# A change to a kernel

A Trainium2 kernel in Tile for eight cores. Each change is traced through the code before it is run; then its result is given, and at the end why.

## The inputs

From the reference program:

~~~python
D_MODEL = 1024
BATCH = 1
SEQ = 1024
DEPTH = 1
CTX_LEN = 256
GRID_W = 64
MIX_WIDTH = D_MODEL
POOL_WIDTH = MIX_WIDTH // 2
POOL_GROUPS = 4
POOL_GROUP_W = POOL_WIDTH // POOL_GROUPS
POOL_WINDOWS = (2, 4, 8, 16)
GLA_WIDTH = MIX_WIDTH - POOL_WIDTH
GLA_HEADS = 4
GLA_DV = GLA_WIDTH // GLA_HEADS
GLA_DK = GLA_DV // 2
GLA_QK = GLA_HEADS * GLA_DK
GATE_RANK = 16
GATE_NORM = 16.0
CHUNK = 32
N_EXPERTS = 16
N_GROUPS = 4
EXPERTS_PER_GROUP = N_EXPERTS // N_GROUPS
TOP_K = 2
D_EXPERT = D_MODEL // 2
MOE_BLOCK = 128
N_MOD = 6
EPS = 1e-6
IN_SPLITS = (POOL_WIDTH, POOL_WIDTH + GLA_QK, POOL_WIDTH + 2 * GLA_QK,
             POOL_WIDTH + 2 * GLA_QK + GLA_WIDTH, POOL_WIDTH + 2 * GLA_QK + 2 * GLA_WIDTH)
IN_WIDTH = IN_SPLITS[-1] + 2 * GATE_RANK
kernel_name = "hybrid_pool_gla_moe_prefix_dit"
_drawn_inputs = setup_float32
def setup_float32(seed: int = 0) -> dict:
    key = jax.random.key(0)
    ks = jax.random.split(key, 22)
    nrm = lambda kk, shape, scale: scale * jax.random.normal(kk, shape, jnp.float32)
    return {
        "x": nrm(ks[0], (BATCH, SEQ, D_MODEL), 1.0),
        "c": nrm(ks[1], (BATCH, D_MODEL), 1.0),
        "ctx": nrm(ks[2], (BATCH, CTX_LEN, D_MODEL), 1.0),
        "c_ctx": nrm(ks[3], (D_MODEL,), 1.0),
        "w_mod": nrm(ks[4], (DEPTH, D_MODEL, N_MOD * D_MODEL), 0.5 * D_MODEL ** -0.5),
        "b_mod": nrm(ks[5], (DEPTH, N_MOD * D_MODEL), 0.02),
        "norm1": 1.0 + nrm(ks[6], (DEPTH, D_MODEL), 0.05),
        "norm2": 1.0 + nrm(ks[7], (DEPTH, D_MODEL), 0.05),
        "w_in": nrm(ks[8], (DEPTH, D_MODEL, IN_WIDTH), D_MODEL ** -0.5),
        "w_gk2": nrm(ks[9], (DEPTH, 2, GATE_RANK, GLA_QK), GATE_RANK ** -0.5),
        "b_gk": nrm(ks[10], (DEPTH, 2, GLA_QK), 0.5),
        "w_pool": nrm(ks[11], (DEPTH, POOL_GROUPS, POOL_GROUP_W, POOL_GROUP_W), POOL_GROUP_W ** -0.5),
        "pool_scale": 1.0 + nrm(ks[12], (DEPTH, POOL_WIDTH), 0.1),
        "gla_gain": 1.0 + nrm(ks[13], (DEPTH, GLA_DV), 0.05),
        "w_out": nrm(ks[14], (DEPTH, MIX_WIDTH, D_MODEL), MIX_WIDTH ** -0.5),
        "w_router": nrm(ks[15], (D_MODEL, N_EXPERTS), D_MODEL ** -0.5),
        "router_bias": nrm(ks[16], (N_EXPERTS,), 0.01),
        "w1": nrm(ks[17], (DEPTH, N_EXPERTS, D_MODEL, D_EXPERT), D_MODEL ** -0.5),
        "w3": nrm(ks[18], (DEPTH, N_EXPERTS, D_MODEL, D_EXPERT), D_MODEL ** -0.5),
        "w2": nrm(ks[19], (DEPTH, N_EXPERTS, D_EXPERT, D_MODEL), D_EXPERT ** -0.5),
        "norm_f": 1.0 + nrm(ks[20], (D_MODEL,), 0.05),
    }
def setup_float32(seed=0):
    import zlib
    import numpy as np
    out = dict(_drawn_inputs(seed))
    spreads = {}
    factors = {'ctx': 4.025, 'c_ctx': 4.714, 'gla_gain': 3.256}
    for name, (base, spread) in spreads.items():
        noise = np.random.default_rng([zlib.crc32(name.encode()), seed]).standard_normal(out[name].shape)
        drawn = base * np.exp(spread * noise) if base else spread * noise
        out[name] = __import__('jax').numpy.asarray(drawn.astype(out[name].dtype))
    for name, factor in factors.items():
        out[name] = (out[name] * factor).astype(out[name].dtype)
    return out
def setup_inputs():
    return {k: jnp.asarray(v).astype(jnp.bfloat16) for k, v in setup_float32(0).items()}
~~~

## The kernel

This version passes the check below. Parts that the changes do not touch are left out, as marked.

~~~python
import numpy as np
import ml_dtypes
from concourse import mybir, bass
from concourse.libnrt import PhysicalAddress, get_dma_mask_from_physical, logical_to_physical_core_id
ALL = ("core_a", "core_b", "hbm")
GRP = [list(range(8))]
BF = mybir.dt.bfloat16
F32 = mybir.dt.float32
I32 = mybir.dt.int32
ENG = (mybir.EngineType.PE, mybir.EngineType.Activation, mybir.EngineType.DVE, mybir.EngineType.Pool, mybir.EngineType.SP)
OP = mybir.AluOpType
AF = mybir.ActivationFunctionType
AX = mybir.AxisListType
CAP = 40
GROUPS = ((0, 16), (16, 16), (32, 8))
NJ = len(GROUPS)
WINDOWS = (2, 4, 8, 16)
BIG = 1e30
def input_shard_spec():
    return {
        "x": (None, ALL, None),
        "ctx": (None, ALL, None),
        "c": (None, ALL),
        "c_ctx": (ALL,),
        "w_mod": (None, ALL, None),
    }
def _box(n, w):
    m = np.zeros((n, n))
    for i in range(n):
        lo, hi = max(i - w // 2, 0), min(i + w - w // 2, n)
        m[lo:hi, i] = 1.0 / (hi - lo)
    return m
def _tables():
    t = np.arange(128)
    s = t[:, None]
    i = t[None, :]
    ident = np.eye(128)
    kt = np.zeros((128, 2, 4, 128))
    qt = np.zeros((128, 2, 128))
    for d in range(2):
        cum = (s <= i) if d == 0 else (s >= i)
        for c in range(4):
            ref = (t <= 32 * c + 15) if d == 0 else (t >= 32 * c + 16)
            kk = ref[:, None].astype(float) - cum
            valid = (t < 32 * (c + 1)) if d == 0 else (t >= 32 * c)
            kt[:, d, c, :] = kk * valid[None, :]
            cols = slice(32 * c, 32 * c + 32)
            qt[:, d, cols] = cum[:, cols].astype(float) - ref[:, None]
    kst = np.stack([(s > i), (s < i)], 1).astype(float)
    mask = np.stack([(s <= i), (s >= i)], 1).astype(float)
    iota = np.tile(1.0 + np.arange(CAP)[None, :], (128, 1)).astype(float)
# ... lines 52 to 56 left out
    p = np.arange(128)
    for g, w in enumerate(WINDOWS):
        rm, cm = _box(16, w), _box(64, w)
        for a in range(8):
# ... lines 61 to 63 left out
        cols[:, g, :] = np.kron(np.eye(2), cm)
    cols[:, 4, 0:64] = (p[:, None] % 64 == np.arange(64)[None, :])
    bf = ml_dtypes.bfloat16
    return early.astype(bf), late.astype(bf), rows.reshape(8, 128, -1).astype(bf), cols.reshape(128, -1).astype(bf)
def kernel(tc, ins, outs):
    nc = tc.nc
    V, A, T, G, S = nc.vector, nc.scalar, nc.tensor, nc.gpsimd, nc.sync
# ... lines 71 to 75 left out
    cols_d = nc.inline_tensor(cols_np, name="cols_tab")
    def bc(ap, shape):
        return ap.to_broadcast(shape)
    def after(load, inst):
        tc.add_manual_dep(load.ins, inst.ins.name,
                          mybir.DependencyInfo(mybir.DependencyClass.Sync, mybir.DependencyReason.DATA),
                          reason="load issue order")
    NS = 2 * CAP
    with tc.sbuf_pool(name="rx", bufs=1) as rx, tc.sbuf_pool(name="sb", bufs=1) as sb, \
            tc.sbuf_pool(name="wk", bufs=1) as wk, tc.psum_pool(name="ps", bufs=8) as ps, tc.manual_schedule():
        def bank(shape, dt=F32, name="bank"):
            return ps.tile(shape, dt, tag="b", name=name)
        def warmup(n):
            w = bank([128, 256], name="wb")
            for _ in range(n):
                T.matmul(w[:], ident, early[:], start=True, stop=True)
        def sload(dst, src, eng=None):
            return (eng or S).dma_start(out=dst, in_=src)
        m1g = rx.tile([128, 8, 32], F32, name="m1g")
        m2g = rx.tile([128, 8, 32], F32, name="m2g")
        kvr = rx.tile([128, 8, 2, 2, 33], BF, name="kvr")
        snr = rx.tile([128, 8, 2, 32], BF, name="snr")
        ug = rx.tile([128, 8, 512], BF, name="ug")
        xrecv = [rx.tile([128, 8, 4 * NS], BF, name=f"xrecv{i}") for i in range(2)]
        yrt = [[rx.tile([8 * n, 1024], BF, name=f"yrecv{i}{c0}") for c0, n in GROUPS] for i in range(2)]
        warm = sb.tile([1, 2], F32, name="warm")
        V.memset(warm[:], 0.0)
        def preload(func, src=None):
            A.activation(warm[:, 1:2], warm[:, 0:1] if src is None else src, func)
        preload(AF.Tanh)
        cp = sb.tile([2, 128], BF, name="cp")
        sload(cp[0:1, :], ins["c"][:, :])
        sload(cp[1:2, :], ins["c_ctx"][:].rearrange("(o p) -> o p", o=1), A)
        wm1 = sb.tile([128, 2048], BF, tag="wm1", name="wm1")
        sload(wm1[:], ins["w_mod"][0, :, 0:2048])
        early = sb.tile([128, 256], BF, name="early")
        sload(early[:], early_d[:, :], A)
        xt = sb.tile([128, 1024], BF, name="xt")
        sload(xt[:], ins["x"][0, :, :])
        ct = sb.tile([32, 1024], BF, name="ct")
        sload(ct[:], ins["ctx"][0, :, :], A)
        ident = early[:, 0:128]
        ones = early[:, 128:256]
        vp = sb.tile([69, 128], BF, name="vp")
        sload(vp[0:48, :], ins["b_mod"][0, :].rearrange("(a p) -> a p", p=128), G)
        sload(vp[48:56, :], ins["norm1"][0, :].rearrange("(a p) -> a p", p=128), G)
        winQK = sb.tile([128, 8, 512], BF, tag="W0", name="winQK")
        def load_win(lo, hi, tag, nm):
            t = winQK[:, :, lo - 512:hi - 512] if tag == "W0" else sb.tile([128, 8, hi - lo], BF, tag=tag, name="win" + nm)
            return t, sload(t[:], ins["w_in"][0, :, lo:hi].rearrange("(k p) f -> p k f", p=128))
        sload(vp[56:64, :], ins["norm2"][0, :].rearrange("(a p) -> a p", p=128))
        sload(vp[64:68, :], ins["pool_scale"][0, :].rearrange("(a p) -> a p", p=128))
        sload(vp[68:69, :], ins["gla_gain"][:, :])
        winR, _ = load_win(2048, 2080, "WR", "R")
        w2g = sb.tile([33, 512], BF, name="w2g")
        V.memset(w2g[:], 0.0)
        sload(w2g[0:16, 0:256], ins["w_gk2"][0, 0, :, :])
        sload(w2g[16:32, 256:512], ins["w_gk2"][0, 1, :, :])
        sload(w2g[32:33, :], ins["b_gk"][:, :, :].rearrange("o n k -> o (n k)"), G)
        late = sb.tile([128, late_np.shape[1]], BF, name="late")
        KST = late[:, 0:256].rearrange("p (d f) -> p d f", d=2)
        KT = late[:, 256:1280].rearrange("p (d f) -> p d f", d=2)
        QT = late[:, 1280:1536].rearrange("p (d f) -> p d f", d=2)
        MASK = late[:, 1536:1792].rearrange("p (d f) -> p d f", d=2)
        TRI = KST[:, 1, :]
        IOTA = late[:, 1792:1792 + CAP]
        mhalf = sb.tile([128, 4], F32, name="mhalf")
        V.memset(mhalf[:], -0.5)
        onesf = sb.tile([128, 128], F32, name="onesf")
        V.memset(onesf[:], 1.0)
        ss = sb.tile([128, 1], F32, name="ss")
        ssc = sb.tile([32, 1], F32, name="ssc")
        rT = sb.tile([33, 160], BF, name="rT")
        V.memset(rT[32:33, :], 1.0)
        rp = sb.tile([128, 8], F32, name="rp")
        V.memset(rp[:], -BIG)
        w4 = sb.tile([128, 4], F32, name="w4")
        for g in range(4):
            V.memset(w4[:, g:g + 1], 4.0 - g)
        gates = {}
        wm2 = sb.tile([128, 4096], BF, tag="wm2", name="wm2")
        rowt = sb.tile([128, 64], BF, name="rowt")
        colt = sb.tile([128, 5, 128], BF, name="colt")
        wpool = sb.tile([128, 4, 128], BF, name="wpool")
        wr = sb.tile([128, 8, 16], BF, name="wr")
        rbias = sb.tile([128, 16], BF, name="rbias")
        wouth = [sb.tile([128, 4, 1024], BF, tag=f"og{i}", name=f"wout{i}") for i in range(2)]
        normfb = sb.tile([128, 1024], BF, name="normfb")
        pid = S.partition_id()
        gates["m1"] = sload(rowt[:], rows_d[bass.ds(pid, 1), :, :].rearrange("o p f -> (o p) f"))
        winK, _ = load_win(768, 1024, "W0", "K")
        winV, _ = load_win(1024, 1536, "W1", "V")
        sload(late[:, 0:256], late_d[:, 0:256])
        sload(colt[:], cols_d[:, :].rearrange("p (g f) -> p g f", g=5))
        winU, _ = load_win(0, 512, "W2", "U")
        winQ, _ = load_win(512, 768, "W0", "Q")
        sload(late[:, 256:], late_d[:, 256:])
        sload(rbias[:], ins["router_bias"][:].rearrange("(o e) -> o e", o=1).to_broadcast([128, 16]))
        sload(wm2[:], ins["w_mod"][0, :, 2048:6144])
        winG, gates["kv"] = load_win(1536, 2048, "W3", "G")
        gates["sn"] = sload(wpool[:], ins["w_pool"][0, :, :, :].rearrange("g c d -> c g d"))
        sload(wr[:], ins["w_router"][:, :].rearrange("(k p) f -> p k f", p=128))
        for half in range(2):
            for q in range(2):
                r0 = half * 512 + q * 256
                sload(wouth[half][:, q * 2:q * 2 + 2, :], ins["w_out"][0, r0:r0 + 256, :].rearrange("(k p) f -> p k f", p=128))
        with tc.collective(replica_groups=GRP, sems=7 + 2 * NJ,
                           shared_outs=[m1g[:], m2g[:], kvr[:], snr[:], ug[:], xrecv[0][:], xrecv[1][:],
                                        *[y[:] for ys in yrt for y in ys]]) as cc:
            free = list(cc.sems)
            def gather(dst, src_, pat, mode):
                r = free.pop(0)
                inc = cc.remote_dma_broadcast_einops(dst, src_, remote_sem=r, **{mode: pat})
                cc.wait_inc(r, inc, acquire=[dst])
            th0 = wk.tile([2, 128], F32, name="th0")
            A.activation(th0[:], cp[:], AF.Tanh, scale=0.5)
            preload(AF.Softplus, th0[0:1, 0:1])
            cs = wk.tile([2, 128], F32, name="cs")
            V.scalar_tensor_tensor(cs[:], th0[:], 1.0, cp[:], OP.add, OP.mult)
            csb = wk.tile([2, 128], BF, name="csb")
            V.tensor_scalar(csb[:], cs[:], 0.5, None, OP.mult)
            pc = bank([128, 2], F32)
            T.matmul(pc[:], csb[:], ident[0:2, 0:2], start=True, stop=True)
            cT = sb.tile([128, 2], BF, name="cT")
# ... lines 200 to 203 left out
            m1 = sb.tile([128, 32], F32, name="m1")
# ... lines 205 to 207 left out
            def rstd_of(ss, n, width, nm):
                p = ss.shape[0]
                m = wk.tile([p, width], F32, name=nm + "_m")
                V.tensor_scalar(m[:], ss, 1.0 / n, 1e-6, OP.mult, OP.add)
                r = sb.tile([p, width], F32, name=nm)
                G.tensor_tensor(r[:], m[:], mhalf[0:p, 0:width], OP.pow)
                return r
            junk = wk.tile([128, 1024], BF, tag="junk", name="junk")
            A.activation(junk[:], xt[:], AF.Square, accum_out=ss[:, 0:1])
            rsx = rstd_of(ss[:, 0:1], 1024.0, 1, "rsx")
            junk2 = wk.tile([32, 1024], BF, tag="junk2", name="junk2")
            A.activation(junk2[:], ct[:], AF.Square, accum_out=ssc[:])
            rsc = rstd_of(ssc[:], 1024.0, 1, "rsc")
            xn = sb.tile([128, 1024], BF, tag="xn", name="xn")
            V.tensor_scalar(xn[:], xt[:], rsx[:, 0:1], None, OP.mult)
            pv = bank([128, 69], F32)
            T.matmul(pv[:], vp[:], ident[0:69, 0:69], start=True, stop=True)
            vT = sb.tile([128, 69], F32, name="vT")
            V.tensor_copy(vT[:], pv[:])
            bm, n1T, n2T, psT = vT[:, 0:48], vT[:, 48:56], vT[:, 56:64], vT[:, 64:68]
            gT5 = sb.tile([128, 1], F32, name="gT5")
            V.tensor_scalar(gT5[:], vT[:, 68:69], 0.5, None, OP.mult)
            cn = sb.tile([32, 1024], BF, tag="cn", name="cn")
            V.tensor_scalar(cn[:], ct[:], rsc[0:32, 0:1], None, OP.mult)
            warmup(10)
            px = [bank([128, 4, 128], BF, name=f"px{i}") for i in range(2)]
# ... lines 234 to 242 left out
            m1r = wk.tile([128, 16, 2], F32, name="m1r")
            V.tensor_reduce(m1r[:].rearrange("p a b -> p (a b)"), m1g[:].rearrange("p r f -> p f r"), AX.X, OP.add)
            mA = sb.tile([128, 8, 2], F32, name="mA")
            mB = sb.tile([128, 8, 2], F32, name="mB")
            b1 = bc(bm[:, 0:16].rearrange("p (a o) -> p a o", o=1), [128, 16, 2])
            n1p = wk.tile([128, 8, 2], F32, name="n1p")
            V.scalar_tensor_tensor(n1p[:], b1[:, 8:16, :], 1.0, bc(n1T.rearrange("p (a o) -> p a o", o=1), [128, 8, 2]), OP.add, OP.mult)
            V.tensor_tensor(mA[:], m1r[:, 8:16, :], bc(n1T.rearrange("p (a o) -> p a o", o=1), [128, 8, 2]), OP.mult)
            V.tensor_tensor(mA[:], mA[:], n1p[:], OP.add)
            V.tensor_tensor(mB[:], m1r[:, 0:8, :], b1[:, 0:8, :], OP.add)
            hcf = wk.tile([128, 8, 32], F32, tag="junk2", name="hcf")
            V.tensor_tensor(hcf[:], pcx[:], bc(mA[:, :, 1:2], [128, 8, 32]), OP.mult)
            hc_ = sb.tile([128, 8, 32], BF, name="hc_")
            G.tensor_tensor(hc_[:], hcf[:], bc(mB[:, :, 1:2], [128, 8, 32]), OP.add)
            hx = []
            for k in range(8):
                h = sb.tile([128, 128], BF, name=f"hx{k}")
                pk_ = px[k % 2][:, k // 2, 0:128]
                if k % 2 == 0:
                    V.tensor_scalar(h[:], pk_, mA[:, k, 0:1], mB[:, k, 0:1], OP.mult, OP.add)
                else:
                    A.activation(h[:], pk_, AF.Identity, bias=mB[:, k, 0:1], scale=mA[:, k, 0:1])
                hx.append(h)
            xT = sb.tile([128, 8, 128], BF, name="xT")
            pr = bank([32, 160])
# ... lines 268 to 283 left out
            kvs = sb.tile([128, 8, 2, 2, 33], BF, name="kvs")
            kvw = kvs[:].rearrange("p (a q) x d c -> p x d a q c", a=2)
            spx = sb.tile([128, 512], BF, name="spx")
            spc = sb.tile([32, 512], BF, name="spc")
# ... lines 288 to 290 left out
            rowm = sb.tile([128, 64, 64], BF, tag="rowm", name="rowm")
            for g in range(4):
                G.tensor_tensor(rowm[:, g * 16:g * 16 + 16, :], bc(colt[:, 4:5, 0:64], [128, 16, 64]),
                                bc(rowt[:, g * 16:g * 16 + 16].rearrange("p (a o) -> p a o", o=1), [128, 16, 64]), OP.mult)
            pvx = [bank([128, 256], name=f"pvx{i}") for i in range(2)]
            vx = [sb.tile([128, 256], BF, name=f"vx{i}") for i in range(2)]
            pe = [bank([n, 2, 256], name=f"pe{n}") for n in (128, 32)]
            for x_, (sp, n) in enumerate(((spx, 128), (spc, 32))):
                for d in range(2):
                    T.matmul(pe[x_][:, d, :], KST[0:n, d, 0:n], sp[:, d * 256:(d + 1) * 256], start=True, stop=True)
            ptot = bank([128, 2, 4])
            for x_, (sp, n) in enumerate(((spx, 128), (spc, 32))):
                for c4 in range(4):
                    T.matmul(ptot[:, x_, c4:c4 + 1], sp[:, c4 * 128:(c4 + 1) * 128], ones[0:n, 0:1], start=True, stop=True)
# ... lines 305 to 307 left out
            kvcT = sb.tile([128, 6, 32], BF, name="kvcT")
# ... lines 309 to 314 left out
            vc = sb.tile([32, 512], BF, name="vc")
            khc = wk.tile([32, 2, 256], BF, tag="kh1", name="khc")
# ... lines 317 to 319 left out
            for x_, n in enumerate((128, 32)):
                ek = wk.tile([n, 2, 256], BF, tag=("ea0", "ek1")[x_], name=f"ek{x_}")
                A.activation(ek[:], pe[x_][:], AF.Exp, scale=-1.0 / 16.0)
                eks.append(ek)
            for x_ in range(2):
                A.activation(kvw[:, x_, :, :, :, 32],
                             bc(ptot[:, x_, :].rearrange("p (d a o) -> p d a o", d=2, o=1), [128, 2, 2, 4]), AF.Exp, scale=-1.0 / 16.0)
            V.tensor_copy(vx[0][:], pvx[0][:])
            khx = wk.tile([128, 2, 256], BF, tag="ea1", name="khx")
            V.tensor_tensor(khx[:], eks[0][:], bc(pkx[:].rearrange("p (o f) -> p o f", o=1), [128, 2, 256]), OP.mult)
            V.tensor_tensor(khc[:], eks[1][:], bc(pkt[:, 0:2, :].rearrange("p (o a) f -> p o (a f)", o=1), [32, 2, 256]), OP.mult)
            A.copy(vc[:], pkt[:, 2:6, :].rearrange("p a f -> p (a f)"))
            A.copy(vx[1][:], pvx[1][:])
            def vsl(h):
                return vx[h // 2][:, (h % 2) * 128:(h % 2) * 128 + 128]
            def state(x_, a):
                pk = bank([128, 2, 128], name="pk")
                for d in range(2):
                    for par in range(2):
                        h = a * 2 + par
                        kh_ = (khx, khc)[x_]
                        T.matmul(pk[64 * par:64 * par + 64, d, :], kh_[:, d, h * 64:h * 64 + 64],
                                 vsl(h) if x_ == 0 else vc[:, h * 128:(h + 1) * 128], start=True, stop=True)
                dst = kvs[:, a * 4:a * 4 + 4, x_, :, 0:32].rearrange("p q d c -> p d q c")
                sr = pk[:].rearrange("p d (q c) -> p d q c", c=32)
                return V.tensor_copy(dst, sr) if a == 0 else A.copy(dst, sr)
# ... lines 346 to 349 left out
            negi = sb.tile([128, 128], BF, name="negi")
            V.tensor_scalar(negi[:], ident, -1.0, None, OP.mult)
            pu = bank([128, 512])
            for k in range(8):
                T.matmul(pu[:], hx[k][:], winU[:, k, :], start=(k == 0), stop=(k == 7))
            u = sb.tile([128, 512], BF, name="u")
# ... lines 356 to 361 left out
            qT = sb.tile([128, 2, 128], BF, name="qT")
            kT = sb.tile([128, 2, 128], BF, name="kT")
            A.activation(qT[:], pqk[:, 0:2, :], AF.Copy, scale=0.125)
            A.copy(kT[:], pqk[:, 2:4, :])
            V.tensor_copy(xT[:], pxr[:])
            kts, qts, eas = [], [], []
            for c4 in range(4):
# ... lines 369 to 374 left out
                ea = wk.tile([128, 4, 128], BF, name=f"ea{c4}")
                eb = wk.tile([128, 2, 128], BF, name=f"eb{c4}")
                A.activation(ea[:], pa[:].rearrange("p (c f) -> p c f", c=4), AF.Exp, scale=-1.0 / 16.0)
                A.activation(eb[:], pb[:].rearrange("p (c f) -> p c f", c=2), AF.Exp, scale=-1.0 / 16.0)
                eas.append((ea, eb))
            def keys(c4, eng):
                pair = c4 % 2
                ea, eb = eas[c4]
                kt = sb.tile([128, 4, 128], BF, tag=f"kt{c4}", name=f"kt{c4}")
                qt = sb.tile([128, 2, 128], BF, name=f"qt{c4}")
                eng.tensor_tensor(kt[:], ea[:], bc(kT[:, pair:pair + 1, :], [128, 4, 128]), OP.mult)
                eng.tensor_tensor(qt[:], eb[:], bc(qT[:, pair:pair + 1, :], [128, 2, 128]), OP.mult)
                kts.append(kt)
                qts.append(qt)
            pm2 = bank([128, 32])
            for c in range(32):
                T.matmul(pm2[:, c:c + 1], wm2[:, c * 128:(c + 1) * 128], cT[:, 0:1], start=True, stop=True)
            keys(0, G)
            m2 = sb.tile([128, 32], F32, name="m2")
            A.copy(m2[:], pm2[:])
            keys(1, G)
            af = sb.tile([128, 8, 4], F32, name="af")
            V.tensor_copy(af[:], kvr[:].rearrange("p r x d c -> p r (x d) c")[:, :, :, 32])
            sst_ = [[sb.tile([128, 32], F32, name=f"st{d}{i}") for i in range(2)] for d in range(2)]
            sns = sb.tile([128, 8, 2, 32], BF, name="sns")
            sf = sb.tile([128, 2, 8, 32], F32, name="sf")
            def chain_step(d, o, p_, a_, kv_):
                V.scalar_tensor_tensor(o, p_, a_, kv_, OP.mult, OP.add)
            order = [list(range(8)), list(range(7, -1, -1))]
            prev = [kvr[:, order[d][0], 1, d, 0:32] for d in range(2)]
# ... lines 405 to 420 left out
            tick = sb.tile([1, 1], F32, name="tick")
# ... lines 422 to 425 left out
            thg = wk.tile([128, 512], F32, tag="f2k", name="thg")
# ... lines 427 to 430 left out
            for d in range(2):
                for par in range(2):
# ... lines 433 to 438 left out
                    sT = sb.tile([128, 2, 128], BF, name=f"sT{d}{par}")
                    V.tensor_tensor(sT[:], pp[:], bc(MASK[:, d:d + 1, :], [128, 2, 128]), OP.mult)
                    sTs[d, par] = sT
            sg = wk.tile([128, 512], F32, tag="f2k2", name="sg")
            V.scalar_tensor_tensor(sg[:], thg[:], 1.0, pg[:], OP.add, OP.mult)
            ppool = bank([128, 4, 128])
            for g in range(4):
# ... lines 446 to 448 left out
            pr1 = sb.tile([128, 4, 128], BF, name="pr1")
# ... lines 450 to 462 left out
            mixP = sb.tile([128, 4, 128], BF, name="mixP")
            sso = sb.tile([128, 4], F32, name="sso")
            for par in range(2):
                for pair in range(2):
                    jk = wk.tile([128, 128], BF, name="jk")
                    acc = sso[:, 2 * pair + par:2 * pair + par + 1]
                    A.activation(jk[:], po[par][:, pair, :], AF.Square, accum_out=acc)
            pp2 = bank([128, 4, 128])
            for g in range(4):
                T.matmul(pp2[:, g, :], u[:, g * 128:(g + 1) * 128], negi[:], start=True, stop=False)
                T.matmul(pp2[:, g, :], pr1[:, g, :], colt[:, g, :], start=False, stop=True)
            pl = sb.tile([128, 4, 128], BF, name="pl")
            V.tensor_copy(pl[:], pp2[:])
            rso = rstd_of(sso[:], 128.0, 4, "rso")
            m2v = sb.tile([128, 32], F32, name="m2v")
            V.tensor_reduce(m2v[:], m2g[:].rearrange("p r f -> p f r"), AX.X, OP.add)
            G.tensor_tensor(m2v[:], m2v[:], bm[:, 16:48], OP.add)
            gx1, sx2, gx2 = m2v[:, 0:8], m2v[:, 8:16], m2v[:, 24:32]
            A2 = sb.tile([128, 8], F32, name="A2")
            G.tensor_tensor(A2[:], m2v[:, 16:24], n2T, OP.mult)
            G.tensor_tensor(A2[:], A2[:], n2T, OP.add)
            wr2 = sb.tile([128, 8, 16], F32, name="wr2")
            G.tensor_tensor(wr2[:], wr[:], bc(A2[:].rearrange("p (k o) -> p k o", o=1), [128, 8, 16]), OP.mult)
            lbt = wk.tile([128, 8, 16], F32, name="lbt")
            G.tensor_tensor(lbt[:], wr[:], bc(sx2.rearrange("p (k o) -> p k o", o=1), [128, 8, 16]), OP.mult)
            gd = wk.tile([128, 8, 128], BF, tag="junk", name="gd")
            G.tensor_tensor(gd[:], bc(ident.rearrange("p (o f) -> p o f", o=1), [128, 8, 128]),
                            bc(gx2.rearrange("p (k o) -> p k o", o=1), [128, 8, 128]), OP.mult)
            rb5 = sb.tile([128, 4, 4], F32, name="rb5")
            V.tensor_scalar(rb5[:].rearrange("p a b -> p (a b)"), rbias[:], 0.5, None, OP.add)
            pm = bank([128, 4, 128])
            for g in range(4):
                T.matmul(pm[:, g, :], wpool[:, g, :], pl[:, g, :], start=True, stop=True)
            for g in range(4):
                A.activation(mixP[:, g, :], pm[:, g, :], AF.Copy, scale=psT[:, g:g + 1])
            mixG = sb.tile([128, 4, 128], BF, name="mixG")
            gl = sb.tile([128, 4, 128], BF, name="gl")
# ... lines 500 to 504 left out
            def project(half):
                mx = (mixP, mixG)[half]
                for dch in range(8):
                    for c in range(4):
                        T.matmul(py[dch // 4][:, dch % 4, :], wouth[half][:, c, dch * 128:(dch + 1) * 128], mx[:, c, :],
                                 start=(half == 0 and c == 0 and dch % 4 == 0), stop=(half == 1 and c == 3), skip_group_check=True)
            pgl = bank([128, 4, 128], BF)
            for h in range(4):
                T.transpose(pgl[:, h, :], gl[:, h, :], ident)
            V.tensor_scalar(mixG[:], pgl[:], gT5[:, 0:1], None, OP.mult)
            preload(AF.Silu, gl[0:1, 0, 0:1])
            w13s, w2s = [], []
            def load_expert(e, dsts, who):
                lds = [sload(t[:], ins[nm][0, bass.ds(who, 1), :, :].rearrange("o (k p) f -> p (o k) f", p=128))
                       for t, nm in zip(dsts, ("w1", "w3", "w2"))]
                return lds[0]
            def expert_tiles(e, nm):
                return [sb.tile([128, 8, 512], BF, tag=("W0", "W1", "W2", "W3")[2 * e + i], name=f"{nm}up{e}{i}") for i in range(2)] + \
                    [sb.tile([128, 4, 1024], BF, tag=("wm2", "rowm")[e], name=f"{nm}dn{e}")]
            def own_expert(e):
                t = expert_tiles(e, "own")
                w13s.extend(t[0:2])
                w2s.append(t[2])
                return load_expert(e, t, pid * 2 + e)
            own_expert(0)
            project(0)
            lbs = sb.tile([128, 16], F32, name="lbs")
            V.tensor_reduce(lbs[:], lbt[:].rearrange("p k e -> p e k"), AX.X, OP.add)
            plb = bank([128, 16])
            T.matmul(plb[:], onesf[:], lbs[:], start=True, stop=True)
            lb = sb.tile([128, 16], F32, name="lb")
# ... lines 536 to 538 left out
            x2T = [wk.tile([128, 4, 128], F32, tag=("f2k", "f2k2")[i], name=f"x2T{i}") for i in range(2)]
            sq = [sb.tile([128, 4, 128], BF, tag="xn", name="sq0"), sb.tile([128, 4, 128], BF, tag="cn", name="sq1")]
            x2b = [sb.tile([128, 4, 128], BF, name=f"x2b{i}") for i in range(2)]
            for dch in range(8):
                V.scalar_tensor_tensor(x2T[dch // 4][:, dch % 4, :], py[dch // 4][:, dch % 4, :], gx1[:, dch:dch + 1], xT[:, dch, :], OP.mult, OP.add)
            A.activation(sq[0][:], x2T[0][:], AF.Square)
            for q in range(2):
# ... lines 546 to 555 left out
            x2n = [sb.tile([128, 512], BF, name=f"x2n{i}") for i in range(2)]
# ... lines 557 to 559 left out
            z = wk.tile([128, 16], F32, name="z")
            V.scalar_tensor_tensor(z[:], plg[:], rs2[:, 0:1], lb[:], OP.mult, OP.add)
            s0 = wk.tile([128, 4, 4], F32, name="s0")
            A.activation(s0[:].rearrange("p a b -> p (a b)"), z[:], AF.Tanh, scale=0.5)
            for hf in range(2):
                A.activation(x2n[hf][:], pxt[hf][:], AF.Copy, scale=rs2[:, 0:1])
            sbz = sb.tile([128, 4, 4], F32, name="sbz")
            V.scalar_tensor_tensor(sbz[:], s0[:], 0.5, rb5[:], OP.mult, OP.add)
            prs = wk.tile([128, 4, 6], F32, name="prs")
            V.tensor_tensor(prs[:, :, 0:3], sbz[:, :, 0:3], sbz[:, :, 1:4], OP.add)
            V.tensor_tensor(prs[:, :, 3:5], sbz[:, :, 0:2], sbz[:, :, 2:4], OP.add)
            V.tensor_tensor(prs[:, :, 5:6], sbz[:, :, 0:1], sbz[:, :, 3:4], OP.add)
            gsc = wk.tile([128, 4], F32, name="gsc")
            V.tensor_reduce(gsc[:], prs[:], AX.X, OP.max)
            gmax = wk.tile([128, 1], F32, name="gmax")
            V.tensor_reduce(gmax[:], gsc[:], AX.X, OP.max)
            gew = wk.tile([128, 4], F32, name="gew")
            V.scalar_tensor_tensor(gew[:], gsc[:], gmax[:, 0:1], w4[:], OP.is_ge, OP.mult)
            wmax = wk.tile([128, 1], F32, name="wmax")
            V.tensor_reduce(wmax[:], gew[:], AX.X, OP.max)
            gm = wk.tile([128, 4, 1], F32, name="gm")
            V.tensor_scalar(gm[:, :, 0], gew[:], wmax[:, 0:1], -BIG, OP.not_equal, OP.mult)
            gs = wk.tile([128, 4, 1], F32, name="gs")
            V.tensor_scalar(gs[:, :, 0], gew[:], wmax[:, 0:1], None, OP.is_equal)
            v16 = wk.tile([128, 4, 4], F32, name="v16")
            V.tensor_tensor(v16[:], sbz[:], bc(gm[:], [128, 4, 4]), OP.add)
            m8 = wk.tile([128, 8], F32, name="m8")
            V.max(m8[:], v16[:].rearrange("p a b -> p (a b)"))
            V.tensor_copy(rp[:, 0:2], m8[:, 0:2])
            vr = wk.tile([128, 4, 4], F32, name="vr")
            V.match_replace(vr[:].rearrange("p a b -> p (a b)"), rp[:], v16[:].rearrange("p a b -> p (a b)"), BIG)
            sel = sb.tile([128, 4, 4], BF, name="sel")
            V.scalar_tensor_tensor(sel[:], vr[:], 0.5 * BIG, bc(gs[:], [128, 4, 4]), OP.is_gt, OP.mult)
            self_ = sel[:].rearrange("p a b -> p (a b)")
            warmup(16)
            ppos = bank([128, 16])
            T.matmul(ppos[:], TRI, self_, start=True, stop=True)
            pcnt = bank([1, 16])
            T.matmul(pcnt[:], ones[:, 0:1], self_, start=True, stop=True)
            posm = sb.tile([128, 16], BF, name="posm")
            V.scalar_tensor_tensor(posm[:], ppos[:], 1.0, self_, OP.add, OP.mult)
            P = [sb.tile([128, 8, CAP], BF, tag=f"kt{b}", name=f"P{b}") for b in range(2)]
            for b in range(2):
                V.tensor_tensor(P[b][:], bc(IOTA.rearrange("p (o f) -> p o f", o=1), [128, 8, CAP]),
                                bc(posm[:, b * 8:b * 8 + 8].rearrange("p (e o) -> p e o", o=1), [128, 8, CAP]), OP.is_equal)
            cnti = sb.tile([1, 17], I32, name="cnti")
            V.tensor_copy(cnti[:, 0:16], pcnt[:])
            V.tensor_reduce(cnti[:, 16:17], pcnt[:], AX.X, OP.max)
            warmup(8)
            xsend = [sb.tile([128, 8, 4 * NS], BF, tag=f"xs{i}", name=f"xsend{i}") for i in range(2)]
            for hf in range(2):
                for kk in range(4):
                    k = hf * 4 + kk
                    for b in range(2):
                        pd = bank([128, 4, NS])
                        T.matmul(pd[:].rearrange("p a b -> p (a b)"), x2n[hf][:, kk * 128:(kk + 1) * 128],
                                 P[b][:].rearrange("p e f -> p (e f)"), start=True, stop=True)
                        dst = xsend[hf][:, b * 4:b * 4 + 4, kk * NS:(kk + 1) * NS]
                        who = (V, A, V, A, V, A, V, A)[kk * 2 + b]
                        if who is A:
                            xi = A.activation(dst, pd[:], AF.Identity, bias=sx2[:, k:k + 1], scale=A2[:, k:k + 1])
                        else:
                            who.tensor_scalar(dst, pd[:], A2[:, k:k + 1], sx2[:, k:k + 1], OP.mult, OP.add)
                gather(xrecv[hf][:], xsend[hf][:], "R p S f -> S p R f", "rearrange")
            gx2b = sb.tile([128, 1024], BF, tag="wm1", name="gx2b")
            for hf in range(2):
                pgb = bank([128, 512])
                T.matmul(pgb[:], ones, gd[:, hf * 4:hf * 4 + 4, :].rearrange("p a f -> p (a f)"), start=True, stop=True)
                A.copy(gx2b[:, hf * 512:(hf + 1) * 512], pgb[:])
            warmup(12)
            s1_ = wk.tile([128, 16], F32, name="s1_")
            V.tensor_scalar(s1_[:], s0[:].rearrange("p a b -> p (a b)"), 0.5, 0.5, OP.mult, OP.add)
            wsel = sb.tile([128, 16], F32, name="wsel")
            V.tensor_tensor(wsel[:], s1_[:], self_, OP.mult)
            wsum = wk.tile([128, 1], F32, name="wsum")
            V.tensor_reduce(wsum[:], wsel[:], AX.X, OP.add)
            wrec = wk.tile([128, 1], F32, name="wrec")
            V.reciprocal(wrec[:], wsum[:])
            wn = sb.tile([128, 16], BF, name="wn")
            V.tensor_scalar(wn[:], wsel[:], wrec[:, 0:1], None, OP.mult)
            Pw = []
            for e_ in range(2):
                for j, (c0, n) in enumerate(GROUPS):
                    pw = sb.tile([128, 8, n], BF, name=f"Pw{e_}{j}")
                    for b in range(2):
                        V.tensor_tensor(pw[:, b * 4:b * 4 + 4, :], P[b][:].rearrange("p (r e) c -> p e r c", e=2)[:, e_, :, c0:c0 + n],
                                        bc(wn[:].rearrange("p (r e a) -> p e r a", e=2, a=1)[:, e_, b * 4:b * 4 + 4, :], [128, 4, n]), OP.mult)
                    Pw.append(pw)
            PTt = sb.tile([128, 2, NJ, 128], BF, name="PTt")
            PT = [PTt[0:8 * n, e_, j, :] for e_ in range(2) for j, (c0, n) in enumerate(GROUPS)]
            ov = nc.values_load(cnti[0:1, 16:17], engines=ENG, min_val=0, max_val=128)
            with tc.If(ov > CAP):
                ovw = wk.tile([128, 16], F32, name="ovw")
                V.scalar_tensor_tensor(ovw[:], posm[:], float(CAP), wn[:], OP.is_gt, OP.mult)
                xo = sb.tile([128, 8, 128], BF, tag="xn", name="xo")
                for k in range(8):
                    pt = bank([128, 128])
                    T.matmul(pt[:], x2n[k // 4][:, (k % 4) * 128:(k % 4 + 1) * 128], ident, start=True, stop=True)
                    V.tensor_scalar(xo[:, k, :], pt[:], A2[:, k:k + 1], sx2[:, k:k + 1], OP.mult, OP.add)
                with tc.For_i(0, 16, 1) as ei:
                    ce = nc.values_load(cnti[0:1, bass.ds(ei, 1)], engines=ENG, min_val=0, max_val=128)
                    with tc.If(ce > CAP):
                        far = expert_tiles(1, "far")
                        load_expert(1, far, ei)
                        colb = wk.tile([128, 128], BF, tag="jk", name="colb")
                        V.tensor_scalar(colb[:], ones, ovw[:, bass.ds(ei, 1)], None, OP.mult)
                        prow = bank([128, 128])
                        T.matmul(prow[:], colb[:], ident, start=True, stop=True)
                        row = sb.tile([128, 128], F32, tag="rows", name="row")
                        V.tensor_copy(row[:], prow[:])
                        ho = sb.tile([128, 4, 128], BF, tag="cn", name="ho")
                        for hc in range(4):
                            q1 = bank([128, 128])
                            q3 = bank([128, 128])
                            for q_, w_ in ((q1, far[0]), (q3, far[1])):
                                for k in range(8):
                                    T.matmul(q_[:], w_[:, k, hc * 128:(hc + 1) * 128], xo[:, k, :], start=(k == 0), stop=(k == 7))
                            so = wk.tile([128, 128], F32, tag="so", name="so")
                            A.activation(so[:], q1[:], AF.Silu)
                            V.tensor_tensor(so[:], so[:], row[:], OP.mult)
                            V.tensor_tensor(ho[:, hc, :], so[:], q3[:], OP.mult)
                        for dch in range(8):
                            qy = bank([128, 128])
                            for hc in range(4):
                                T.matmul(qy[:], far[2][:, hc, dch * 128:(dch + 1) * 128], ho[:, hc, :], start=(hc == 0), stop=(hc == 3))
                            xd = x2T[dch // 4][:, dch % 4, :]
                            V.scalar_tensor_tensor(xd, qy[:], gx2[:, dch:dch + 1], xd, OP.mult, OP.add)
                for hf in range(2):
                    A.copy(x2b[hf][:], x2T[hf][:])
            after(own_expert(1), xi)
            sload(normfb[:], ins["norm_f"][:].rearrange("(o e) -> o e", o=1).to_broadcast([128, 1024]))
            og = [sb.tile([128, 8, 512], BF, tag=f"og{i}", name=f"og{i}") for i in range(2)]
            for i in range(2):
                G.memset(og[i][:], 0.0)
            for e in range(2):
                xe = [xrecv[hf][:].rearrange("p r (k e c) -> p k e r c", k=4, e=2) for hf in range(2)]
                hTt = [sb.tile([128, 4, 8, n], BF, name=f"hTt{e}{c0}") for c0, n in GROUPS]
                hb = {}
                def up(hc, ks):
                    if hc not in hb:
                        hb[hc] = (bank([128, 8, CAP], name="p1"), bank([128, 8, CAP], name="p3"))
                    for i in range(2):
                        for k in ks:
                            T.matmul(hb[hc][i][:], w13s[2 * e + i][:, k, hc * 128:(hc + 1) * 128], xe[k // 4][:, k % 4, e],
                                     start=(k == 0), stop=(k == 7))
                ahead = 3 if e == 0 else 0
                for hc in range(ahead):
                    up(hc, range(4))
                if e == 0:
                    ppt = bank([128, 2, NJ, 128], BF, name="ppt")
                    for e_ in range(2):
                        for j, (c0, n) in enumerate(GROUPS):
                            T.transpose(ppt[0:8 * n, e_, j, :], Pw[e_ * NJ + j][:].rearrange("p r a -> p (r a)"), ident)
                    A.copy(PTt[:, :, 0:2, :], ppt[:, :, 0:2, :])
                    A.copy(PTt[0:64, :, 2, :], ppt[0:64, :, 2, :])
                for hc in range(4):
                    up(hc, range(4 if hc < ahead else 0, 8))
                    p1, p3 = hb[hc]
                    s1 = wk.tile([128, 8, CAP], BF, name=f"s1{hc % 2}")
                    A.activation(s1[:], p1[:], AF.Silu)
                    for j, (c0, n) in enumerate(GROUPS):
                        V.tensor_tensor(hTt[j][:, hc], s1[:, :, c0:c0 + n], p3[:, :, c0:c0 + n], OP.mult)
                for j, (c0, n) in enumerate(GROUPS):
                    ysend = sb.tile([8 * n, 1024], BF, tag=f"ys{j}", name=f"ysend{e}{j}")
                    for hf in range(2):
# ... lines 725 to 729 left out
        with tc.collective(replica_groups=GRP, shared_outs=[og[0][:], og[1][:]], sems=2, stream="fin") as cc:
            p3s = [bank([128, 512], name="p3a"), bank([128, 512], name="p3b")]
            ssf = sb.tile([128, 2], F32, name="ssf")
            pn = [wk.tile([128, 512], F32, tag="f2k", name="pn0"), wk.tile([128, 512], F32, tag="f2k2", name="pn1")]
# ... lines 734 to 736 left out
            for e in range(2):
                for j in range(NJ):
                    for hf in range(2):
                        T.matmul(p3s[hf][:], PT[e * NJ + j], yrt[e][j][:, hf * 512:(hf + 1) * 512], start=False, stop=(e == 1 and j == NJ - 1), skip_group_check=True)
            for hf in range(2):
                jf = wk.tile([128, 512], BF, tag=("junk", "junk2")[hf], name=f"jf{hf}")
                A.activation(jf[:], p3s[hf][:], AF.Square, accum_out=ssf[:, hf:hf + 1])
                V.tensor_tensor(pn[1 - hf][:], p3s[1 - hf][:], normfb[:, (1 - hf) * 512:(2 - hf) * 512], OP.mult)
            sst = sb.tile([128, 1], F32, name="sst")
            V.tensor_tensor(sst[:], ssf[:, 0:1], ssf[:, 1:2], OP.add)
            rsf = rstd_of(sst[:], 1024.0, 1, "rsf")
            ot = [sb.tile([128, 512], BF, name=f"ot{i}") for i in range(2)]
            V.tensor_scalar(ot[0][:], pn[0][:], rsf[:, 0:1], None, OP.mult)
            A.activation(ot[1][:], pn[1][:], AF.Copy, scale=rsf[:, 0:1])
            for arm in tc.SwitchCoreId([mybir.EngineType.Pool]):
                rank = arm.logical % 8
                base = arm.logical - rank
                def phys(q):
                    return logical_to_physical_core_id(base + q, arm.node_id_4)
# ... lines 756 to 766 left out
        ov = out[0, :, :].rearrange("(r p) f -> p r f", p=128)
        for i, eng in enumerate((S, A)):
            eng.dma_start(out=ov[:, 0, i * 512:(i + 1) * 512], in_=ot[i][:])
        for i, eng in enumerate((S, A)):
            eng.dma_start(out=ov[:, 1:8, i * 512:(i + 1) * 512], in_=og[i][:, 1:8, :])
~~~

## The check

Each version is built for the chip and then run in the instruction-level simulator with its race detector on. The run must end, and the outputs must be finite and agree with the reference within bounds. A version can fail by a data race, a semaphore race, a deadlock, NaN or inf, wrong values, a read of memory that it has not written, or a refusal by the build. The simulator fills memory that was never written with NaN and refuses most reads of bytes that still belong to an earlier tile. Tile gives a tile its slot at its first write; tiles of one tag take their slots in the order in which the code first writes them, while other ready work may be reordered; a deadlock over slots is found when the kernel is built.

## Change 1, to the kernel above

~~~diff
--- before.py
+++ after.py
@@ -605,6 +605,15 @@
             cnti = sb.tile([1, 17], I32, name="cnti")
             V.tensor_copy(cnti[:, 0:16], pcnt[:])
             V.tensor_reduce(cnti[:, 16:17], pcnt[:], AX.X, OP.max)
+            s1_ = wk.tile([128, 16], F32, name="s1_")
+            G.tensor_scalar(s1_[:], s0[:].rearrange("p a b -> p (a b)"), 0.5, 0.5, OP.mult, OP.add)
+            wsel = sb.tile([128, 16], F32, name="wsel")
+            G.tensor_tensor(wsel[:], s1_[:], self_, OP.mult)
+            wsum = wk.tile([128, 1], F32, name="wsum")
+            wjk = wk.tile([128, 16], BF, name="wjk")
+            A.activation(wjk[:], wsel[:], AF.Copy, accum_out=wsum[:])
+            wn = sb.tile([128, 16], BF, name="wn")
+            G.tensor_tensor(wn[:], wsel[:], bc(wsum[:], [128, 16]), OP.divide)
             warmup(8)
             xsend = [sb.tile([128, 8, 4 * NS], BF, tag=f"xs{i}", name=f"xsend{i}") for i in range(2)]
             for hf in range(2):
@@ -627,26 +636,6 @@
                 T.matmul(pgb[:], ones, gd[:, hf * 4:hf * 4 + 4, :].rearrange("p a f -> p (a f)"), start=True, stop=True)
                 A.copy(gx2b[:, hf * 512:(hf + 1) * 512], pgb[:])
             warmup(12)
-            s1_ = wk.tile([128, 16], F32, name="s1_")
-            V.tensor_scalar(s1_[:], s0[:].rearrange("p a b -> p (a b)"), 0.5, 0.5, OP.mult, OP.add)
-            wsel = sb.tile([128, 16], F32, name="wsel")
-            V.tensor_tensor(wsel[:], s1_[:], self_, OP.mult)
-            wsum = wk.tile([128, 1], F32, name="wsum")
-            V.tensor_reduce(wsum[:], wsel[:], AX.X, OP.add)
-            wrec = wk.tile([128, 1], F32, name="wrec")
-            V.reciprocal(wrec[:], wsum[:])
-            wn = sb.tile([128, 16], BF, name="wn")
-            V.tensor_scalar(wn[:], wsel[:], wrec[:, 0:1], None, OP.mult)
-            Pw = []
-            for e_ in range(2):
-                for j, (c0, n) in enumerate(GROUPS):
-                    pw = sb.tile([128, 8, n], BF, name=f"Pw{e_}{j}")
-                    for b in range(2):
-                        V.tensor_tensor(pw[:, b * 4:b * 4 + 4, :], P[b][:].rearrange("p (r e) c -> p e r c", e=2)[:, e_, :, c0:c0 + n],
-                                        bc(wn[:].rearrange("p (r e a) -> p e r a", e=2, a=1)[:, e_, b * 4:b * 4 + 4, :], [128, 4, n]), OP.mult)
-                    Pw.append(pw)
-            PTt = sb.tile([128, 2, NJ, 128], BF, name="PTt")
-            PT = [PTt[0:8 * n, e_, j, :] for e_ in range(2) for j, (c0, n) in enumerate(GROUPS)]
             ov = nc.values_load(cnti[0:1, 16:17], engines=ENG, min_val=0, max_val=128)
             with tc.If(ov > CAP):
                 ovw = wk.tile([128, 16], F32, name="ovw")
@@ -688,6 +677,16 @@
                     A.copy(x2b[hf][:], x2T[hf][:])
             after(own_expert(1), xi)
             sload(normfb[:], ins["norm_f"][:].rearrange("(o e) -> o e", o=1).to_broadcast([128, 1024]))
+            Pw = []
+            for e_ in range(2):
+                for j, (c0, n) in enumerate(GROUPS):
+                    pw = sb.tile([128, 8, n], BF, name=f"Pw{e_}{j}")
+                    for b in range(2):
+                        V.tensor_tensor(pw[:, b * 4:b * 4 + 4, :], P[b][:].rearrange("p (r e) c -> p e r c", e=2)[:, e_, :, c0:c0 + n],
+                                        bc(wn[:].rearrange("p (r e a) -> p e r a", e=2, a=1)[:, e_, b * 4:b * 4 + 4, :], [128, 4, n]), OP.mult)
+                    Pw.append(pw)
+            PTt = sb.tile([128, 2, NJ, 128], BF, name="PTt")
+            PT = [PTt[0:8 * n, e_, j, :] for e_ in range(2) for j, (c0, n) in enumerate(GROUPS)]
             og = [sb.tile([128, 8, 512], BF, tag=f"og{i}", name=f"og{i}") for i in range(2)]
             for i in range(2):
                 G.memset(og[i][:], 0.0)
~~~

### Trace

1. Hunks in order.
- Hunk 1, after `cnti`: `s1_`, `wsel`, `wsum`, new `wjk` [128,16] BF, and `wn`. The arithmetic moves from V to G, the sum to A through `accum_out`, and the normalisation to one G divide. No PSUM bank is touched.
- Hunk 2 removes the V chain (with `wrec`), the six `Pw` tiles, `PTt` and `PT` from before the overflow `If`.
- Hunk 3 re-adds `Pw`, `PTt`, `PT` unchanged, after `own_expert(1)` and `normfb` and before `og`.

2. Operands of the first G line. `G.tensor_scalar(s1_, s0, 0.5, 0.5, mult, add)` reads `s0`, an F32 SBUF tile written by `A.activation(s0[:]..., AF.Tanh, scale=0.5)`. GpSimd cannot reach PSUM, and nothing here is in PSUM. The value is 0.5·tanh(z/2)+0.5, the sigmoid, as before. The tag `s0` is not seen reused.

3. `G.tensor_tensor(wsel, s1_, self_, mult)` takes F32 and BF inputs. Is a mixed pair accepted? The kernel already has `G.tensor_tensor(wr2[:], wr[:], bc(A2...))` with BF and F32 on this engine. `self_` is a view of `sel`, which V wrote by `scalar_tensor_tensor(sel...)` before `ppos`, so the bytes exist. The Trainium skill's GPSIMD page warns that consecutive Pool instructions are not a barrier across cores. Here partition p reads partition p, which one core serves, and Tile places the semaphores.

4. `A.activation(wjk, wsel, AF.Copy, accum_out=wsum)`: does `wsum` need a prior zero? `ss`, `sso` and `ssf` are filled by the same form with no printed memset (`ss` is only allocated), and each result is read as a plain sum. `wsum` is F32, so only the discarded `wjk` is BF. The ScalarE tables page says the accumulator adds the fp32 results, so the sum does not go through `wjk`'s rounding. The sum covers 16 columns, two of them selected. Copy sits in every table set as filler, so no wrong table is met.

5. `G.tensor_tensor(wn, wsel, bc(wsum, [128,16]), divide)`: shapes are [128,16] against [128,1] broadcast, output BF. Broadcast operands on G stand in `hc_`, and a BF output from F32 stands in `gd`. Divide itself appears nowhere else in the printed code; `OP.pow` on G does, in `rstd_of`. The Trainium skill does not say which ALU operations a Pool tensor_tensor admits, so a refusal remains a residual risk with no line behind it.
Zero divisor? `sel` marks the entries `match_replace` turned into BIG, times `gs`: that leaves two positions of the maximal group, where `gs` is 1. Each contributes a positive sigmoid, so `wsum` > 0. The quotient equals the old reciprocal product up to fp32 rounding.

6. Engine order under `tc.manual_schedule()`. G: `s1_`, `wsel`, `wn`. A: Copy between them, then the xsend activations. G's `wn` waits for A's Copy, which waits for G's `wsel`, earlier on G. A's Copy precedes every xsend activation, which needs `pd` from PE, itself after `P` and `warmup(8)`. None of those needs `wn`. If the gathers are issued through G, they come behind `wn`, whose inputs depend on no gather of `xrecv`. No cycle appears.

7. Removed block: what waited on it? `ovw` inside the `If` reads `posm` and `wn`; `wn` is now written earlier, by G. `wrec` has no other printed reader. `Pw` feeds only `T.transpose(ppt..., Pw[...])` in the `e == 0` trip, and `PT` the final matmuls; both definitions precede these.

8. Does anything in the `If` overwrite the late `Pw` inputs? Its tags are `xn`, `cn`, `W2`, `W3`, `rowm`, `jk`, `rows`, `so` and own names, plus PSUM `b`. `P` holds `kt0` and `kt1`; the `kt0` predecessor was written by `keys(0, G)` earlier. No later tile takes `kt0`, `kt1` or `wn` in the printed code, so P survives.

9. `Pw` loops: e_=0, j=0, c0=0, n=16, b=0 writes `pw[:,0:4,:]` and b=1 writes `pw[:,4:8,:]`; the middle j=1 has c0=16, n=16; last e_=1, j=2, c0=32, n=8 ends at CAP=40. Each tile is full before its transpose reads 8·n = 128, 128, 64 columns. `Pw` order gives index `e_*NJ+j`, 0 to 5, as read.

10. Manual edge: `after(own_expert(1), xi)` still sees the last A activation as `xi`; `Pw` on V has no dependence on those loads. `og` memsets stay behind `Pw` in code but run on G. Space: `wjk` costs 32 bytes a partition and `wrec` leaves; growth is negligible.

11. Weighing: no read precedes its write, no cycle forms, and the values agree with the old ones. The riskiest new access is V's late read of `wn`, across G and A, in `Pw`; the dataflow `wn` → `Pw` → `T.transpose` closes it. The remaining doubt is divide's admission on G. The forecast is a pass.

Verdict before the run: it passes the check (chance of passing: 86 in 100).

### Result

The version was refused by the build.

~~~text
AssertionError: tensor_tensor on nc.gpsimd: divide with in0 dt.float32, in1 dt.float32 and out dt.bfloat16 has no Pool-engine datapath: with a floating-point out the Pool engine runs only pow, or add, subtract and mult on floating-point inputs (neuron-cc: NCC_IBIR766 "the Pool engine only supports pow/add/subtract/mult for float TensorTensor", or NCC_IXCG966 / NCC_IXCG083 when in0 is a 32- or 64-bit integer); use nc.vector.tensor_tensor
~~~

## Trying a fix

Step 5 raised this doubt. The message names the added `G.tensor_tensor(wn[:], ..., OP.divide)`: in0 `wsel` and in1 `wsum` are float32, out `wn` bfloat16. Pool runs only pow, add, subtract and mult there. The repair must supply V's reciprocal, then multiply on G; no other printed G line divides.

~~~diff
--- before.py
+++ after.py
@@ -614,5 +614,7 @@
             A.activation(wjk[:], wsel[:], AF.Copy, accum_out=wsum[:])
             wn = sb.tile([128, 16], BF, name="wn")
-            G.tensor_tensor(wn[:], wsel[:], bc(wsum[:], [128, 16]), OP.divide)
+            wrec = wk.tile([128, 1], F32, name="wrec")
+            V.reciprocal(wrec[:], wsum[:])
+            G.tensor_tensor(wn[:], wsel[:], bc(wrec[:], [128, 16]), OP.mult)
             warmup(8)
             xsend = [sb.tile([128, 8, 4 * NS], BF, tag=f"xs{i}", name=f"xsend{i}") for i in range(2)]
~~~

The multiply takes float32 inputs into bfloat16, as `gd` does with a broadcast on G, and the removed code ran the same `V.reciprocal`. V now waits for A's sum, which waits for G's `wsel`; neither needs a later V line, so no cycle forms. `wrec` returns with four bytes of data per partition, and `wrec[:]` keeps the broadcast shape. The remaining risk is a fault in the moved `Pw` block or in space, hidden by the refusal; it looks small. Chance of passing: 88 in 100.

The patched version passed the check.

The run confirms that the patched version builds and passes the check; it was not run on a chip. The patch cures the fault. It gives up a V-free normalisation: `V.reciprocal` now waits for A's sum. The message also admits pow on Pool, which could give the reciprocal there, so the try's "must supply V's reciprocal" is too strict. The forecast's "takes float32 inputs into bfloat16, as `gd` does" is false: `gd` multiplies the BF `ident` by the F32 `gx2`.

## Why change 1 failed

The deciding rule comes from the message: with a floating-point output, a Pool `tensor_tensor` on floating-point inputs has no divide. The refusal falls when the instruction is built, before any schedule or value matters. The starting kernel was protected because it normalised on the Vector engine, with `V.reciprocal(wrec[:], wsum[:])` and a `V.tensor_scalar` multiply.

On a chip. The build refuses this version, so no program exists and nothing reaches a chip.

The trace in hindsight. Step 5 met the deciding line and let it go. It noted "Divide itself appears nowhere else in the printed code" and that `OP.pow` does, then wrote "a refusal remains a residual risk with no line behind it", and step 11 forecast a pass. It had leaned on broadcast operands and a BF output being admitted on Pool, which `hc_` and `gd` show for add and mult only. Its "a BF output from F32 stands in `gd`" was also loose: `gd` multiplies the BF `ident` by the F32 `gx2`, and the printed case with two F32 inputs and a BF output is `hc_`, an add. Step 11 then named V's late read of `wn` as the riskiest new access; the patched version keeps that read, and the divide was the line to weigh.

The printed code held evidence. Every printed `G.tensor_tensor` of the starting kernel uses add, mult or pow, while the reciprocal of `wsum` stayed on V. That pattern is a strong hint rather than the rule, which the message gives.

Step 7's "`wrec` has no other printed reader" was right. Steps 2 to 4 and 8 to 10 concern lines that the patched version keeps, apart from `wrec` in step 10, which the patch brings back, and its run shows no fault there. Step 6's order gains one link: G's last `wn` line now also waits for V's reciprocal, and the build and the run found no cycle.

To carry over. When a change moves an elementwise operation to the Pool engine, check the ALU operation itself against what Pool runs for that output dtype: for a floating-point `tensor_tensor` only pow, or add, subtract and mult on floating-point inputs. An operation the kernel never uses on that engine deserves weight as a possible refusal, though absence alone does not decide it: no printed G line subtracts, and the message allows subtract.
